# Gated block: spatial mixing, causal convolution, embedding gate, RMS norms

A Trainium2 kernel in raw Bass, and a series of changes to it. Each change is traced through the code, then its result is given.

The kernel walks the sequence in blocks of 512 tokens, and each block runs 46 weight units. Sync loads a unit into one of two `w_raw` slots, scalar writes its float32r high part to `w_hi`, and vector (gpsimd for the first two units) writes the remainder to `w_lo`. Tensor forms three products per pair into six `acc` PSUM banks, while two `small` banks hold transposes and the token mixing. Scalar and vector drain those banks for gates, convolution and norms, and vector computes each reciprocal root by integer seed and Newton steps. Counting semaphores order everything; `wait_bank` drops a wait only where `w_lo_ready` already proves that the earlier bank was read.

## The inputs

The reference program's inputs, by name, type and shape:

~~~text
x: float32 [1, 2048, 1024]
p: float32 [1, 1, 2048, 256]
norm_g: float32 [1, 1024]
w_in: float32 [1, 1024, 3584]
ln_v_g: float32 [1, 512]
ln_v_b: float32 [1, 512]
w_s: float32 [1, 4, 128, 128]
b_s: float32 [1, 4, 128]
conv_w: float32 [1, 512, 3]
w_out: float32 [1, 1024, 1024]
ple_norm_g: float32 [1, 1024]
w_ple_gate: float32 [1, 1024, 1024]
w_ple_proj: float32 [1, 256, 1024]
final_g: float32 [1024]
~~~

## The kernel

This version passes the check below.

~~~python
from contextlib import ExitStack
import concourse.bass as bass
from concourse import mybir
P = 128
HALF = 512
F32 = mybir.dt.float32
F32R = mybir.dt.float32r
I32 = mybir.dt.int32
BF16 = mybir.dt.bfloat16
ALU = mybir.AluOpType
ACT = mybir.ActivationFunctionType
EPS = 1e-6
RSQRT_MAGIC = 0x5F3759DF
NEWTON_ROUNDS = 3
V0, T0, O0, G0, UNITS = 0, 4, 28, 36, 46
Q = 4 * UNITS
PARTS = ("z_a", "u", "h", "gate_c", "gate_b", "z_b")
O_CHUNKS = ((4, 5), (6, 7), (0, 1), (2, 3))
def unit_kind(u):
    if u < T0:
        return "V", 0, u
    if u < O0:
        return "T", (u - T0) // 6, (u - T0) % 6
    if u < G0:
        return "O", (u - O0) // 4, (u - O0) % 4
    half, part = divmod(u - G0, 5)
    return ("P", half, 0) if part == 0 else ("G", half, part - 1)
READERS = (["act"] * 4 + ["dve", "dve", "act", "dve", "dve", "dve"] * 4 + ["dve"] * 8 + ["act"] * 16)
ACC_BANKS = 6
ACT_READS = READERS.count("act")
DVE_READS = READERS.count("dve")
def acc_index(u, tile):
    kind, a, part = unit_kind(u)
    if kind == "V":
        return tile
    if kind == "T":
        return u
    if kind == "O":
        return 28 + 4 * a + tile
    return 36 + 8 * a + (4 if kind == "G" else 0) + tile
def bank_of(n):
    return (n if n < 8 else n + 2) % ACC_BANKS
def unit_of(n):
    return max(u for u in range(UNITS) if n in (acc_index(u, 0), acc_index(u, 3)) or acc_index(u, 0) < n < acc_index(u, 3))
def reads_through(n):
    return READERS[:n + 1].count(READERS[n])
READ_FIRST = (32, 36, 46)
JOBS_AFTER = {
    27: [("mix", 0, 0), ("mix", 1, 0)],
    28: [("mix", 2, 0), ("mix", 3, 0)],
    29: [("xt", 0, 0), ("xt", 0, 1)],
    30: [("pt", 0, 0), ("pt", 1, 0)],
    31: [("xt", 1, 0), ("xt", 1, 1)],
    32: [("x1t", 0, 0), ("x1t", 1, 0)],
    33: [("x1t", 2, 0), ("x1t", 3, 0)],
    36: [("x1t", 0, 1), ("x1t", 1, 1)],
    37: [("x1t", 2, 1), ("x1t", 3, 1)],
    41: [("xt", 2, 0), ("xt", 2, 1)],
    42: [("xt", 3, 0), ("xt", 3, 1)],
}
JOBS = sum(len(v) for v in JOBS_AFTER.values())
PRO_JOBS = 10
def jobs_of(last):
    return [(u, job) for u in sorted(JOBS_AFTER) for job in JOBS_AFTER[u] if not (last and job[0] == "xt")]
def build(nc, x, p, norm_g, w_in, ln_v_g, ln_v_b, w_s, b_s, conv_w, w_out, ple_norm_g, w_ple_gate,
          w_ple_proj, final_g, out):
    _, seq, d = x.shape
    width = ln_v_g.shape[1]
    heads, chunk = b_s.shape[1], b_s.shape[2]
    ple = p.shape[3]
    KC = d // P
    TILES = HALF // P
    BLOCKS = seq // HALF
    KP = ple // P
    assert (KC, TILES, heads, chunk, width, KP) == (8, 4, 4, P, HALF, 2)
    COLUMN0 = {"u": 0, "v": width, "z_a": 2 * width, "h": 3 * width, "gate_b": 4 * width,
               "gate_c": 5 * width, "z_b": 6 * width}
    x_tiles = x[0].rearrange("(b i p) d -> b i p d", i=TILES, p=P)
    x_block = x[0].rearrange("(b i p) d -> b p i d", i=TILES, p=P)
    p_block = p[0, 0].rearrange("(b i p) c -> b p i c", i=TILES, p=P)
    out_tiles = out[0].rearrange("(b i p) d -> b i p d", i=TILES, p=P)
    w_in_k = w_in[0].rearrange("(k p) n -> p k n", p=P)
    w_out_k = w_out[0].rearrange("(k p) n -> p k n", p=P)
    w_gate_k = w_ple_gate[0].rearrange("(k p) n -> p k n", p=P)
    w_proj_k = w_ple_proj[0].rearrange("(k p) n -> p k n", p=P)
    with ExitStack() as ctx:
        def sb(name, shape, dt):
            return ctx.enter_context(nc.sbuf_tensor(name, shape, dt))
        def sem(name):
            return ctx.enter_context(nc.semaphore(name))
        hn_hi = sb("hn_hi", [P, KC, HALF], F32R)
        hn_lo = sb("hn_lo", [P, KC, HALF], F32R)
        mix_hi = sb("mix_hi", [P, KC, HALF], F32R)
        mix_lo = sb("mix_lo", [P, KC, HALF], F32R)
        x1_hi = sb("x1_hi", [P, KC, HALF], F32R)
        x1_lo = sb("x1_lo", [P, KC, HALF], F32R)
        pt_hi = sb("pt_hi", [P, KP, HALF], F32R)
        pt_lo = sb("pt_lo", [P, KP, HALF], F32R)
        wst_hi = sb("wst_hi", [P, heads, P], F32R)
        wst_lo = sb("wst_lo", [P, heads, P], F32R)
        w_hi = sb("w_hi", [P, 2, 2 * HALF], F32R)
        w_lo = sb("w_lo", [P, 2, 2 * HALF], F32R)
        ones_r = sb("ones_r", [P, P], F32R)
        w_raw = sb("w_raw", [P, 2, 2 * HALF], F32)
        x_in = sb("x_in", [P, 2, d], F32)
        x_res = sb("x_res", [P, TILES, d], F32)
        norm_b = sb("norm_b", [P, d], F32)
        final_b = sb("final_b", [P, d], F32)
        uz = sb("uz", [P, TILES, HALF], F32)
        v_raw = sb("v_raw", [P, TILES, HALF], F32)
        mix_add = sb("mix_add", [P, heads, P], F32)
        p_nat = sb("p_nat", [P, TILES, ple], F32)
        ident = sb("ident", [P, P], F32)
        xc = sb("xc", [P, HALF + 2], F32)
        xc_tail = sb("xc_tail", [P, heads, 2], F32)
        conv = sb("conv", [P, HALF], F32)
        h_copy = sb("h_copy", [P, HALF], F32)
        gate = sb("gate", [P, 2, HALF], F32)
        branch = sb("branch", [P, 2, HALF], F32)
        square = sb("square", [P, d], BF16)
        ln_g_c = sb("ln_g_c", [P, heads], F32)
        ln_b_c = sb("ln_b_c", [P, heads], F32)
        conv_c = sb("conv_c", [P, heads, 3], F32)
        ple_c = sb("ple_c", [P, KC], F32)
        bn = sb("bn", [P, TILES, 6], F32)
        mean_var = sb("mean_var", [P, TILES, 2], F32)
        sums = sb("sums", [P, 16], F32)
        var = sb("var", [P, 16], F32)
        shifted = sb("shifted", [P, 16], I32)
        rstd = sb("rstd", [P, 16], F32)
        newton = sb("newton", [P, 16], F32)
        warm = sb("warm", [P, 2], F32)
        C_V, C_X, C_X1, C_X2 = 0, 4, 8, 12
        acc = ctx.enter_context(nc.psum_tensor("acc", [P, ACC_BANKS, HALF], F32))
        small = ctx.enter_context(nc.psum_tensor("small", [P, 2, HALF], F32))
        w_landed = [sem("w_landed0"), sem("w_landed1")]
        x_first_landed = [sem(f"x_first_landed{i}") for i in range(TILES)]
        x_in_landed = [sem("x_in_landed0"), sem("x_in_landed1")]
        x_res_landed = sem("x_res_landed")
        p_landed = sem("p_landed")
        norm_landed = sem("norm_landed")
        const_landed = sem("const_landed")
        w_s_landed = sem("w_s_landed")
        out_stored = sem("out_stored")
        quarters = sem("quarters")
        mix_done = sem("mix_done")
        xt_done = sem("xt_done")
        pt_done = sem("pt_done")
        x1t_done = sem("x1t_done")
        wst_done = sem("wst_done")
        w_hi_ready = sem("w_hi_ready")
        acc_read_act = sem("acc_read_act")
        sigmoid_ready = sem("sigmoid_ready")
        branch_hi_ready = sem("branch_hi_ready")
        v_hi_ready = sem("v_hi_ready")
        small_hi_ready = sem("small_hi_ready")
        squares_done = sem("squares_done")
        w_lo_ready = sem("w_lo_ready")
        acc_read_dve = sem("acc_read_dve")
        small_read = sem("small_read")
        v_norm_ready = sem("v_norm_ready")
        v_lo_ready = sem("v_lo_ready")
        branch_ready = sem("branch_ready")
        branch_lo_ready = sem("branch_lo_ready")
        xn_ready = sem("xn_ready")
        x2_ready = sem("x2_ready")
        y_ready = sem("y_ready")
        rstd_ready = sem("rstd_ready")
        vec_step = sem("vec_step")
        ident_ready = sem("ident_ready")
        masked = sem("masked")
        pool_set = sem("pool_set")
        VEC_PRO, VEC_BLOCK = 23, 92
        EVENTS_PRO, EVENTS = 2, 5
        block = ctx.enter_context(nc.Block())
        def w_source(u):
            kind, a, part = unit_kind(u % UNITS)
            if kind == "V":
                return w_in_k[:, 2 * part:2 * part + 2, COLUMN0["v"]:COLUMN0["v"] + HALF]
            if kind == "T":
                c = COLUMN0[PARTS[part]] + a * P
                return w_in_k[:, :, c:c + P]
            cols = slice(a * HALF, (a + 1) * HALF)
            if kind == "O":
                k = O_CHUNKS[part][0]
                return w_out_k[:, k:k + 2, cols]
            if kind == "P":
                return w_proj_k[:, :, cols]
            return w_gate_k[:, 2 * part:2 * part + 2, cols]
        def w_view(t, u):
            k = KC if unit_kind(u % UNITS)[0] == "T" else 2
            return t[:, u % 2, :].rearrange("p (k n) -> p k n", k=k)
        def quarter(b, u, tile=3):
            return b * Q + 4 * u + tile + 1
        def event(b, e):
            return b * EVENTS + EVENTS_PRO + e + 1
        def over_blocks(eng, body):
            with eng.Fori(0, BLOCKS - 1) as b:
                body(b, False)
            body(BLOCKS - 1, True)
        @block.sync
        def _(sp):
            def load_w(b, u):
                if not (isinstance(b, int) and b == 0 and u < 2):
                    sp.wait_ge(w_lo_ready, b * UNITS + u - 1)
                sp.dma_start(w_view(w_raw, u), w_source(u)).then_inc(w_landed[u % 2], 16)
            sp.sem_inc(out_stored, 16 * TILES)
            for i in range(TILES):
                sp.dma_start(x_res[:, i, :], x_tiles[0, i]).then_inc(x_first_landed[i], 16)
                if i == 1:
                    sp.dma_start(norm_b[:, :], norm_g[0:1, :].to_broadcast([P, d])).then_inc(norm_landed, 16)
            load_w(0, 0)
            load_w(0, 1)
            sp.dma_start(uz[:, 0, :].rearrange("t (h s) -> t h s", h=heads),
                         w_s[0].rearrange("h t s -> t h s")).then_inc(w_s_landed, 16)
            sp.dma_start(uz[:, 1, :], b_s.rearrange("l h t -> l (h t)").to_broadcast([P, heads * P])).then_inc(const_landed, 16)
            load_w(0, 2)
            with nc.allow_non_contiguous_dma(reason="a few hundred parameters, once"):
                sp.dma_start(ln_g_c[:, :], ln_v_g[0].rearrange("(h p) -> p h", p=P)).then_inc(const_landed, 16)
                sp.dma_start(ln_b_c[:, :], ln_v_b[0].rearrange("(h p) -> p h", p=P)).then_inc(const_landed, 16)
                sp.dma_start(conv_c[:, :, :], conv_w[0].rearrange("(h p) k -> p h k", p=P)).then_inc(const_landed, 16)
                sp.dma_start(ple_c[:, :], ple_norm_g[0].rearrange("(k p) -> p k", p=P)).then_inc(const_landed, 16)
            load_w(0, 3)
            sp.dma_start(final_b[:, :], final_g.rearrange("(l n) -> l n", l=1).to_broadcast([P, d])).then_inc(const_landed, 16)
            for u in range(4, 8):
                load_w(0, u)
            def body(b, last):
                for u in range(8, UNITS if last else UNITS + 8):
                    load_w(b, u)
                    if u == 12:
                        sp.wait_ge(out_stored, (b + 1) * (16 * TILES))
                        sp.wait_ge(xt_done, b * 8 + 8)
                        sp.dma_start(x_res[:, :, :], x_block[b]).then_inc(x_res_landed, 16)
                        sp.dma_start(p_nat[:, :, :], p_block[b]).then_inc(p_landed, 16)
                    if u == 8 and not last:
                        for i in (0, 1):
                            sp.wait_ge(xt_done, b * 8 + 6 + 2 * i)
                            sp.dma_start(x_in[:, i, :], x_tiles[b + 1, i]).then_inc(x_in_landed[i], 16)
                    if u in (31, 33) and not last:
                        i = 2 if u == 31 else 3
                        sp.wait_ge(xt_done, b * 8 + 8 + 2 * (i - 1))
                        sp.dma_start(x_in[:, i % 2, :], x_tiles[b + 1, i]).then_inc(x_in_landed[i % 2], 16)
                for i in range(TILES):
                    sp.wait_ge(y_ready, b * TILES + i + 1)
                    sp.dma_start(out_tiles[b, i], x_res[:, i, :]).then_inc(out_stored, 16)
            over_blocks(sp, body)
            sp.wait_ge(out_stored, (BLOCKS + 1) * TILES * 16)
        @block.gpsimd
        def _(pool):
            pool.memset(warm[:, 0:1], 0.0).then_inc(pool_set, 1)
            pool.memset(ident[:, :], 0.0).then_inc(pool_set, 1)
            pool.memset(xc_tail[:, :, :], 0.0).then_inc(pool_set, 1)
            pool.wait_ge(pool_set, 3)
            pool.affine_select(out=ident[:, :], in_=ident[:, :], compare_op=ALU.not_equal, fill=1.0, base=0,
                               pattern=[[-1, P]], channel_multiplier=1).then_inc(ident_ready, 1)
            for u in (0, 1):
                pool.wait_ge(w_hi_ready, u + 1)
                pool.tensor_tensor(w_lo[:, u, :], w_raw[:, u, :], w_hi[:, u, :].bitcast(F32),
                                   ALU.subtract).then_inc(w_lo_ready, 1)
            pool.wait_ge(w_s_landed, 16)
            wsn = uz[:, 0, :].rearrange("t (h s) -> t h s", h=heads)
            pool.affine_select(out=wsn, in_=wsn, compare_op=ALU.is_ge, fill=0.0, base=0,
                               pattern=[[0, heads], [-1, P]], channel_multiplier=1).then_inc(masked, 1)
        @block.tensor
        def _(pe):
            def product(ps, left_hi, left_lo, right_hi, right_lo, first, last):
                pe.matmul(ps, left_hi, right_hi, start=first, stop=False)
                pe.matmul(ps, left_hi, right_lo, start=False, stop=False)
                return pe.matmul(ps, left_lo, right_hi, start=False, stop=last)
            def wait_bank(b, u, n):
                before = [m for m in range(n) if bank_of(m) == bank_of(n)]
                if before:
                    m = before[-1]
                    if unit_of(m) <= u - 3:
                        return
                    if READERS[m] == "act":
                        pe.wait_ge(acc_read_act, b * ACT_READS + reads_through(m))
                    else:
                        pe.wait_ge(acc_read_dve, b * DVE_READS + reads_through(m))
                    return
                m = max(m for m in range(len(READERS)) if bank_of(m) == bank_of(n))
                if unit_of(m) > UNITS + u - 3 and not (isinstance(b, int) and b == 0):
                    pe.wait_ge(acc_read_act, b * ACT_READS + reads_through(m) - ACT_READS)
            def unit(b, u, tiles=range(TILES)):
                kind, a, part = unit_kind(u)
                pe.wait_ge(w_lo_ready, b * UNITS + u + 1)
                hi, lo = w_view(w_hi, u), w_view(w_lo, u)
                if kind == "T":
                    n = acc_index(u, 0)
                    wait_bank(b, u, n)
                    for k in range(KC):
                        ins = product(acc[:, bank_of(n), :], hi[:, k, :], lo[:, k, :],
                                      hn_hi[:, k, :], hn_lo[:, k, :], k == 0, k == KC - 1)
                        if k % 2:
                            ins.then_inc(quarters, 1)
                    return
                left_hi, left_lo, k0, first, last = {
                    "V": (hn_hi, hn_lo, 2 * part, part == 0, part == 3),
                    "O": (mix_hi, mix_lo, O_CHUNKS[part][0], part == 0, part == 3),
                    "P": (pt_hi, pt_lo, 0, True, True),
                    "G": (x1_hi, x1_lo, 2 * part, part == 0, part == 3),
                }[kind]
                for i in tiles:
                    n = acc_index(u, i)
                    if first:
                        wait_bank(b, u, n)
                    for kk in range(2):
                        k, t = k0 + kk, slice(i * P, (i + 1) * P)
                        ins = product(acc[:, bank_of(n), :], left_hi[:, k, t], left_lo[:, k, t],
                                      hi[:, kk, :], lo[:, kk, :], first and kk == 0, last and kk == 1)
                    ins.then_inc(quarters, 1)
            def transposes(bank, sources, done):
                for n, s in enumerate(sources):
                    ins = pe.transpose(small[:, bank, n * P:(n + 1) * P], s, ident[:, :])
                ins.then_inc(done, 1)
            def first_xt(i):
                pe.wait_ge(xn_ready, i + 1)
                for half in range(2):
                    if i:
                        pe.wait_ge(small_read, 2 * i + half - 1)
                    transposes(half, [x_res[:, i, (4 * half + k) * P:(4 * half + k + 1) * P] for k in range(4)], xt_done)
            def first_v(i):
                pe.wait_ge(small_read, 2 * i + 2)
                unit(0, 0, (i,))
            pe.wait_ge(ident_ready, 1)
            first_xt(0)
            first_xt(1)
            first_v(0)
            first_xt(2)
            first_v(1)
            first_xt(3)
            first_v(2)
            pe.wait_ge(masked, 1)
            pe.wait_ge(small_read, 7)
            transposes(0, [uz[:, 0, h * P:(h + 1) * P] for h in range(heads)], wst_done)
            first_v(3)
            pe.wait_ge(small_read, 9)
            pe.matmul(small[:, 1, :], ones_r[:, :], wst_hi[:, :, :], start=True, stop=False)
            pe.matmul(small[:, 1, :], ones_r[:, :], wst_lo[:, :, :], start=False, stop=True).then_inc(wst_done, 1)
            def body(b, last):
                index = {job: n for n, (_, job) in enumerate(jobs_of(last))}
                def small_count(job):
                    return b * JOBS + PRO_JOBS + index[job] + 1
                for u in range(1, UNITS if last else UNITS + 1):
                    if u == UNITS:
                        pe.wait_ge(small_read, b * JOBS + PRO_JOBS + JOBS)
                        unit(b + 1, 0)
                        continue
                    kind, a, part = unit_kind(u)
                    if kind == "O" and a == 0:
                        pe.wait_ge(branch_lo_ready, b * 8 + 2 * (part + 1))
                    if kind == "P" and a == 0:
                        pe.wait_ge(small_read, small_count(("pt", 1, 0)))
                    if kind == "G" and a == 0 and part in (0, 2):
                        pe.wait_ge(small_read, small_count(("x1t", 3, part // 2)))
                    unit(b, u)
                    for job in JOBS_AFTER.get(u, ()):
                        if job not in index:
                            continue
                        what, i, half = job
                        n = index[job]
                        pe.wait_ge(small_read, b * JOBS + PRO_JOBS + n - 1)
                        if what == "mix":
                            pe.wait_ge(v_lo_ready, b * TILES + TILES)
                            for c in range(TILES):
                                hs = slice(i * P, (i + 1) * P)
                                ins = product(small[:, n % 2, c * P:(c + 1) * P], x1_hi[:, c, hs], x1_lo[:, c, hs],
                                              wst_hi[:, i, :], wst_lo[:, i, :], True, True)
                            ins.then_inc(mix_done, 1)
                        elif what == "xt":
                            pe.wait_ge(xn_ready, b * TILES + TILES + i + 1)
                            xt_bank = n % 2
                            transposes(xt_bank, [x_in[:, i % 2, (4 * half + k) * P:(4 * half + k + 1) * P]
                                                 for k in range(4)], xt_done)
                        elif what == "pt":
                            pe.wait_ge(p_landed, b * 16 + 16)
                            transposes(n % 2, [p_nat[:, t, i * P:(i + 1) * P] for t in range(TILES)], pt_done)
                        else:
                            pe.wait_ge(acc_read_dve, b * DVE_READS + reads_through(28 + 4 * half + i))
                            transposes(n % 2, [x_res[:, i, (4 * half + k) * P:(4 * half + k + 1) * P]
                                               for k in range(4)], x1t_done)
            over_blocks(pe, body)
        @block.scalar
        def _(act):
            def sigmoid_table():
                act.activation(warm[:, 1:2], warm[:, 0:1], ACT.Sigmoid)
            def split_hi(b, u):
                act.wait_ge(w_landed[u % 2], (b * (UNITS // 2) + u // 2 + 1) * 16)
                if not (isinstance(b, int) and b == 0 and u < 2):
                    act.wait_ge(quarters, b * Q + 4 * (u - 1))
                if unit_kind(u % UNITS)[0] == "G":
                    k = 2 * unit_kind(u)[2]
                    for kk in range(2):
                        ins = act.activation(w_view(w_hi, u)[:, kk, :], w_view(w_raw, u)[:, kk, :], ACT.Copy,
                                             scale=ple_c[:, k + kk:k + kk + 1])
                else:
                    ins = act.activation(w_hi[:, u % 2, :], w_raw[:, u % 2, :], ACT.Copy)
                ins.then_inc(w_hi_ready, 1)
            def squares(source, col, done):
                if done is not None:
                    act.wait_ge(squares_done, done)
                act.activation(square[:, :], source, ACT.Square, accum_out=sums[:, col:col + 1]).then_inc(squares_done, 1)
            def x2_squares(b, last, i):
                act.wait_ge(x2_ready, b * 8 + 4 + i + 1)
                squares(x_res[:, i, :], C_X2 + i, b * 12 + 4 + (4 if last else 8) + i)
            def small_hi(bank, target):
                k = target.shape[1]
                act.activation(target, small[:, bank, :].rearrange("p (k n) -> p k n", k=k),
                               ACT.Copy).then_inc(small_hi_ready, 1)
            def hn_part(t, i, half):
                return t[:, 4 * half:4 * half + 4, i * P:(i + 1) * P]
            act.wait_ge(pool_set, 1)
            sigmoid_table()
            for i in range(TILES):
                act.wait_ge(x_first_landed[i], 16)
                squares(x_res[:, i, :], C_X + i, i or None)
            split_hi(0, 0)
            for i in range(TILES):
                for half in range(2):
                    act.wait_ge(xt_done, 2 * i + half + 1)
                    small_hi(half, hn_part(hn_hi, i, half))
                if i == 1:
                    split_hi(0, 1)
            act.wait_ge(wst_done, 1)
            small_hi(0, wst_hi[:, :, :])
            for u in range(2, 5):
                split_hi(0, u)
            PRO_HI, HI_JOBS = 9, JOBS - heads
            def body(b, last):
                jobs = jobs_of(last)
                sigmoid_table()
                for slot in range(4, 50):
                    if slot not in READ_FIRST and (not last or slot + 1 < UNITS):
                        split_hi(b, slot + 1)
                    kind, a, part = unit_kind(slot - 1) if slot <= UNITS else ("end", 0, 0)
                    if slot == 4:
                        for i in range(TILES):
                            act.wait_ge(quarters, quarter(b, 3, i))
                            act.activation(v_raw[:, i, :], acc[:, bank_of(acc_index(3, i)), :], ACT.Copy).then_inc(acc_read_act, 1)
                    if kind == "T":
                        bank = acc[:, bank_of(acc_index(slot - 1, 0)), :]
                        what = PARTS[part]
                        if what in ("z_a", "z_b"):
                            g = 0 if what == "z_a" else 1
                            act.wait_ge(quarters, quarter(b, slot - 1))
                            if a:
                                if g == 0:
                                    act.wait_ge(acc_read_dve, b * DVE_READS + 5 * (a - 1) + 2)
                                else:
                                    act.wait_ge(branch_ready, b * 8 + a)
                            act.activation(gate[:, g, :], bank, ACT.Sigmoid).then_inc(sigmoid_ready, 1)
                        if what == "u":
                            act.wait_ge(v_norm_ready, b * TILES + a + 1)
                            act.activation(x1_hi[:, a, :], v_raw[:, a, :], ACT.Copy).then_inc(v_hi_ready, 1)
                        if what == "h":
                            act.wait_ge(quarters, quarter(b, slot - 1))
                            if a:
                                act.wait_ge(acc_read_dve, b * DVE_READS + 5 * (a - 1) + 3)
                            act.activation(h_copy[:, :], bank, ACT.Copy).then_inc(acc_read_act, 1)
                        if what == "z_b":
                            act.wait_ge(branch_ready, b * 8 + a + 1)
                            act.activation(mix_hi[:, 4 + a, :], branch[:, a % 2, :], ACT.Copy).then_inc(branch_hi_ready, 1)
                    if kind == "P":
                        for i in range(TILES):
                            act.wait_ge(quarters, quarter(b, slot - 1, i))
                            act.activation((uz, v_raw)[a][:, i, :], acc[:, bank_of(acc_index(slot - 1, i)), :],
                                           ACT.Copy).then_inc(acc_read_act, 1)
                    if kind == "G" and part == 3:
                        if a == 0:
                            act.wait_ge(rstd_ready, event(b, 1 if last else 3))
                        for i in range(TILES):
                            act.wait_ge(quarters, quarter(b, slot - 1, i))
                            if 4 * a + i >= 2:
                                act.wait_ge(x2_ready, b * 8 + 4 * a + i - 1)
                            act.activation(gate[:, i % 2, :], acc[:, bank_of(acc_index(slot - 1, i)), :],
                                           ACT.Sigmoid, scale=rstd[:, C_X1 + i:C_X1 + i + 1]).then_inc(acc_read_act, 1)
                            if last and a and i:
                                x2_squares(b, last, i - 1)
                    if slot in READ_FIRST and (not last or slot + 1 < UNITS):
                        split_hi(b, slot + 1)
                    for n, (u, (what, i, half)) in enumerate(jobs):
                        if u != slot - 1:
                            continue
                        if what == "mix":
                            act.wait_ge(branch_ready, b * 8 + 4 + i + 1)
                            act.activation(mix_hi[:, i, :], branch[:, i % 2, :], ACT.Copy).then_inc(branch_hi_ready, 1)
                        elif what == "xt":
                            act.wait_ge(xt_done, b * 8 + 8 + 2 * i + half + 1)
                            small_hi(n % 2, hn_part(hn_hi, i, half))
                        elif what == "pt":
                            act.wait_ge(pt_done, b * KP + i + 1)
                            small_hi(n % 2, pt_hi[:, i:i + 1, :])
                        else:
                            act.wait_ge(x1t_done, b * 8 + 4 * half + i + 1)
                            small_hi(n % 2, hn_part(x1_hi, i, half))
                    if slot == 10 and not last:
                        for i in (0, 1):
                            act.wait_ge(x_in_landed[i], (b * 2 + 1) * 16)
                            squares(x_in[:, i, :], C_X + i, b * 12 + 4 + i)
                    if slot == 34 and not last:
                        for i in (2, 3):
                            act.wait_ge(x_in_landed[i % 2], (b * 2 + 2) * 16)
                            squares(x_in[:, i % 2, :], C_X + i, b * 12 + 4 + i)
                    if slot in (38, 39):
                        for i in ((0, 1) if slot == 38 else (2, 3)):
                            act.wait_ge(acc_read_dve, b * DVE_READS + 25 + i)
                            squares(x_res[:, i, :], C_X1 + i, b * 12 + 4 + (0 if last else 4) + i)
                    if slot == 47:
                        for i in range(TILES - 1 if last else 0, TILES):
                            x2_squares(b, last, i)
            over_blocks(act, body)
        @block.vector
        def _(dve):
            steps = [0]
            def mark(ins):
                steps[0] += 1
                ins.then_inc(vec_step, 1)
            def step(b, ins):
                mark(ins)
                wait_steps(b)
            def wait_steps(b):
                if b is None:
                    dve.wait_ge(vec_step, steps[0])
                else:
                    dve.wait_ge(vec_step, b * VEC_BLOCK + VEC_PRO + steps[0])
            def split_lo(b, u):
                dve.wait_ge(w_hi_ready, b * UNITS + u + 1)
                if unit_kind(u % UNITS)[0] == "G":
                    k = 2 * unit_kind(u)[2]
                    for kk in range(2):
                        ins = dve.scalar_tensor_tensor(
                            out=w_view(w_lo, u)[:, kk, :], in0=w_view(w_raw, u)[:, kk, :],
                            scalar=ple_c[:, k + kk:k + kk + 1], in1=w_view(w_hi, u)[:, kk, :].bitcast(F32),
                            op0=ALU.mult, op1=ALU.subtract)
                else:
                    ins = dve.tensor_tensor(w_lo[:, u % 2, :], w_raw[:, u % 2, :],
                                            w_hi[:, u % 2, :].bitcast(F32), ALU.subtract)
                ins.then_inc(w_lo_ready, 1)
            def small_lo(bank, hi, lo):
                k = lo.shape[1]
                dve.tensor_tensor(lo, small[:, bank, :].rearrange("p (k n) -> p k n", k=k),
                                  hi.bitcast(F32), ALU.subtract).then_inc(small_read, 1)
            def hn_part(t, i, half):
                return t[:, 4 * half:4 * half + 4, i * P:(i + 1) * P]
            def mean_squares(b, c0, c1):
                step(b, dve.tensor_scalar(var[:, c0:c1], sums[:, c0:c1], 1.0 / d, EPS, ALU.mult, ALU.add))
            def rsqrt(b, c0, c1):
                y, v, t = (m[:, c0:c1] for m in (rstd, var, newton))
                step(b, dve.tensor_scalar(shifted[:, c0:c1], v.bitcast(I32), 1, None, ALU.logical_shift_right))
                step(b, dve.tensor_scalar(y.bitcast(I32), shifted[:, c0:c1], -1.0, float(RSQRT_MAGIC),
                                          ALU.mult, ALU.add))
                for r in range(NEWTON_ROUNDS):
                    step(b, dve.scalar_tensor_tensor(out=t, in0=y, scalar=-0.5, in1=y, op0=ALU.mult, op1=ALU.mult))
                    step(b, dve.tensor_tensor(t, t, v, ALU.mult))
                    ins = dve.scalar_tensor_tensor(out=y, in0=t, scalar=1.5, in1=y, op0=ALU.add, op1=ALU.mult)
                    if r < NEWTON_ROUNDS - 1:
                        step(b, ins)
                ins.then_inc(rstd_ready, 1)
            def normalise_x(tile, i):
                dve.scalar_tensor_tensor(out=tile, in0=tile, scalar=rstd[:, C_X + i:C_X + i + 1], in1=norm_b[:, :],
                                         op0=ALU.mult, op1=ALU.mult).then_inc(xn_ready, 1)
            def first_lo(i):
                for half in range(2):
                    dve.wait_ge(small_hi_ready, 2 * i + half + 1)
                    small_lo(half, hn_part(hn_hi, i, half), hn_part(hn_lo, i, half))
            step(None, dve.memset(ones_r[:, :].bitcast(F32), 1.0))
            for pair in range(2):
                c0 = C_X + 2 * pair
                dve.wait_ge(squares_done, 2 * pair + 2)
                mean_squares(None, c0, c0 + 2)
                rsqrt(None, c0, c0 + 2)
                if pair == 0:
                    dve.wait_ge(norm_landed, 16)
                    dve.wait_ge(rstd_ready, 1)
                    normalise_x(x_res[:, 0, :], 0)
                    normalise_x(x_res[:, 1, :], 1)
            dve.wait_ge(rstd_ready, 2)
            first_lo(0)
            normalise_x(x_res[:, 2, :], 2)
            first_lo(1)
            normalise_x(x_res[:, 3, :], 3)
            first_lo(2)
            first_lo(3)
            dve.wait_ge(w_lo_ready, 2)
            dve.wait_ge(small_hi_ready, 9)
            small_lo(0, wst_hi[:, :, :], wst_lo[:, :, :])
            for u in range(2, 5):
                split_lo(0, u)
                if u == 2:
                    dve.wait_ge(wst_done, 2)
                    dve.wait_ge(const_landed, 16 * 6)
                    for h in range(heads):
                        ins = dve.scalar_tensor_tensor(
                            out=mix_add[:, h, :], in0=small[:, 1, h * P:(h + 1) * P], scalar=ln_b_c[:, h:h + 1],
                            in1=uz[:, 1, h * P:(h + 1) * P], op0=ALU.mult, op1=ALU.add)
                    ins.then_inc(small_read, 1)
            assert steps[0] == VEC_PRO
            PRO_HI, HI_JOBS = 9, JOBS - heads
            def body(b, last):
                steps[0] = 0
                jobs = jobs_of(last)
                for slot in range(4, 50):
                    if slot not in READ_FIRST and (not last or slot + 1 < UNITS):
                        split_lo(b, slot + 1)
                    kind, a, part = unit_kind(slot - 1) if slot <= UNITS else ("end", 0, 0)
                    if slot == 4:
                        for i in range(TILES):
                            dve.wait_ge(acc_read_act, b * ACT_READS + i + 1)
                            if i:
                                wait_steps(b)
                            mark(dve.bn_stats(bn[:, i, :], v_raw[:, i, :]))
                            if i:
                                mark(dve.bn_aggr(mean_var[:, i - 1, :], bn[:, i - 1, :]))
                        wait_steps(b)
                        mark(dve.tensor_scalar(var[:, C_V:C_V + 3], mean_var[:, 0:3, 1], EPS, None, ALU.add))
                        mark(dve.bn_aggr(mean_var[:, 3, :], bn[:, 3, :]))
                        wait_steps(b)
                        step(b, dve.tensor_scalar(var[:, C_V + 3:C_V + 4], mean_var[:, 3:4, 1], EPS, None, ALU.add))
                        rsqrt(b, C_V, C_V + 4)
                    if kind == "T":
                        bank = acc[:, bank_of(acc_index(slot - 1, 0)), :]
                        reads = b * DVE_READS + 5 * a
                        what = PARTS[part]
                        dve.wait_ge(quarters, quarter(b, slot - 1)) if what != "h" else None
                        if what == "z_a":
                            dve.wait_ge(sigmoid_ready, b * 8 + 2 * a + 1)
                            dve.tensor_tensor(gate[:, 0, :], bank, gate[:, 0, :], ALU.mult).then_inc(acc_read_dve, 1)
                        if what == "u":
                            dve.wait_ge(acc_read_dve, reads + 1)
                            dve.tensor_tensor(uz[:, a, :], bank, gate[:, 0, :], ALU.mult).then_inc(acc_read_dve, 1)
                            if a == 0:
                                dve.wait_ge(rstd_ready, event(b, 0))
                            dve.tensor_scalar(v_raw[:, a, :], v_raw[:, a, :], mean_var[:, a, 0:1],
                                              rstd[:, C_V + a:C_V + a + 1], ALU.subtract, ALU.mult).then_inc(v_norm_ready, 1)
                            dve.wait_ge(v_norm_ready, b * TILES + a + 1)
                            dve.wait_ge(v_hi_ready, b * TILES + a + 1)
                            dve.tensor_tensor(x1_lo[:, a, :], v_raw[:, a, :], x1_hi[:, a, :].bitcast(F32),
                                              ALU.subtract).then_inc(v_lo_ready, 1)
                        if what == "gate_c":
                            step(b, dve.tensor_copy(xc[:, 0:2], xc_tail[:, a, :]))
                            dve.wait_ge(acc_read_act, b * ACT_READS + 4 + a + 1)
                            dve.tensor_tensor(xc[:, 2:], bank, h_copy[:, :], ALU.mult).then_inc(acc_read_dve, 1)
                            dve.wait_ge(acc_read_dve, reads + 3)
                            step(b, dve.tensor_scalar(conv[:, :], xc[:, 0:HALF], conv_c[:, a, 0:1], None, ALU.mult))
                            for k in (1, 2):
                                step(b, dve.scalar_tensor_tensor(out=conv[:, :], in0=xc[:, k:k + HALF],
                                                                 scalar=conv_c[:, a, k:k + 1], in1=conv[:, :],
                                                                 op0=ALU.mult, op1=ALU.add))
                            step(b, dve.tensor_copy(xc_tail[:, a, :], xc[:, HALF:HALF + 2]))
                        if what == "gate_b":
                            dve.tensor_tensor(conv[:, :], bank, conv[:, :], ALU.mult).then_inc(acc_read_dve, 1)
                        if what == "z_b":
                            dve.wait_ge(sigmoid_ready, b * 8 + 2 * a + 2)
                            dve.tensor_tensor(gate[:, 1, :], bank, gate[:, 1, :], ALU.mult).then_inc(acc_read_dve, 1)
                            dve.wait_ge(acc_read_dve, reads + 5)
                            dve.tensor_tensor(branch[:, a % 2, :], gate[:, 1, :], conv[:, :], ALU.mult).then_inc(branch_ready, 1)
                            dve.wait_ge(branch_ready, b * 8 + a + 1)
                            dve.wait_ge(branch_hi_ready, b * 8 + a + 1)
                            dve.tensor_tensor(mix_lo[:, 4 + a, :], branch[:, a % 2, :], mix_hi[:, 4 + a, :].bitcast(F32),
                                              ALU.subtract).then_inc(branch_lo_ready, 1)
                    if kind == "O" and part == 3:
                        if a == 0:
                            dve.wait_ge(x_res_landed, b * 16 + 16)
                        for i in range(TILES):
                            dve.wait_ge(quarters, quarter(b, slot - 1, i))
                            xh = x_res[:, i, a * HALF:(a + 1) * HALF]
                            dve.tensor_tensor(xh, acc[:, bank_of(acc_index(slot - 1, i)), :], xh, ALU.add).then_inc(acc_read_dve, 1)
                    if kind == "G" and part == 3:
                        for i in range(TILES):
                            dve.wait_ge(acc_read_act, b * ACT_READS + 12 + 8 * a + i + 1)
                            pp = (uz, v_raw)[a][:, i, :]
                            step(b, dve.tensor_tensor(pp, gate[:, i % 2, :], pp, ALU.mult))
                            xh = x_res[:, i, a * HALF:(a + 1) * HALF]
                            dve.tensor_tensor(xh, pp, xh, ALU.add).then_inc(x2_ready, 1)
                    if slot in READ_FIRST and (not last or slot + 1 < UNITS):
                        split_lo(b, slot + 1)
                    hi_jobs = 0
                    for n, (u, (what, i, half)) in enumerate(jobs):
                        if u == slot - 1:
                            if what == "mix":
                                br = branch[:, i % 2, :]
                                dve.wait_ge(mix_done, b * heads + i + 1)
                                dve.scalar_tensor_tensor(
                                    out=br.rearrange("p (c t) -> p c t", c=TILES),
                                    in0=small[:, n % 2, :].rearrange("p (c t) -> p c t", c=TILES),
                                    scalar=ln_g_c[:, i:i + 1],
                                    in1=mix_add[:, i:i + 1, :].to_broadcast([P, TILES, P]),
                                    op0=ALU.mult, op1=ALU.add).then_inc(small_read, 1)
                                dve.wait_ge(small_read, b * JOBS + PRO_JOBS + n + 1)
                                dve.tensor_tensor(br, br, uz[:, i, :], ALU.mult).then_inc(branch_ready, 1)
                                dve.wait_ge(branch_ready, b * 8 + 4 + i + 1)
                                dve.wait_ge(branch_hi_ready, b * 8 + 4 + i + 1)
                                dve.tensor_tensor(mix_lo[:, i, :], br, mix_hi[:, i, :].bitcast(F32),
                                                  ALU.subtract).then_inc(branch_lo_ready, 1)
                            else:
                                dve.wait_ge(small_hi_ready, b * HI_JOBS + PRO_HI + hi_jobs + 1)
                                if what == "pt":
                                    small_lo(n % 2, pt_hi[:, i:i + 1, :], pt_lo[:, i:i + 1, :])
                                else:
                                    th, tl = (hn_hi, hn_lo) if what == "xt" else (x1_hi, x1_lo)
                                    small_lo(n % 2, hn_part(th, i, half), hn_part(tl, i, half))
                        if what != "mix":
                            hi_jobs += 1
                    if not last:
                        if slot in (11, 35):
                            c0 = C_X if slot == 11 else C_X + 2
                            dve.wait_ge(squares_done, b * 12 + 4 + (2 if slot == 11 else 4))
                            mean_squares(b, c0, c0 + 2)
                            rsqrt(b, c0, c0 + 2)
                        for i in {17: (0,), 23: (1,), 39: (2,), 40: (3,)}.get(slot, ()):
                            if i in (0, 2):
                                dve.wait_ge(rstd_ready, event(b, 1 + i // 2))
                            normalise_x(x_in[:, i % 2, :], i)
                    if slot == 40:
                        dve.wait_ge(squares_done, b * 12 + 4 + (4 if last else 8))
                        mean_squares(b, C_X1, C_X1 + 4)
                        rsqrt(b, C_X1, C_X1 + 4)
                    if slot == 47:
                        dve.wait_ge(squares_done, b * 12 + 4 + (8 if last else 12))
                        mean_squares(b, C_X2, C_X2 + 4)
                        rsqrt(b, C_X2, C_X2 + 4)
                    if slot == 49:
                        dve.wait_ge(rstd_ready, event(b, 2 if last else 4))
                        for i in range(TILES):
                            dve.scalar_tensor_tensor(out=x_res[:, i, :], in0=x_res[:, i, :],
                                                     scalar=rstd[:, C_X2 + i:C_X2 + i + 1], in1=final_b[:, :],
                                                     op0=ALU.mult, op1=ALU.mult).then_inc(y_ready, 1)
                if not last:
                    assert steps[0] == VEC_BLOCK, steps[0]
            over_blocks(dve, body)
_INS = ["x", "p", "norm_g", "w_in", "ln_v_g", "ln_v_b", "w_s", "b_s", "conv_w", "w_out", "ple_norm_g",
        "w_ple_gate", "w_ple_proj", "final_g"]
def kernel(**inputs):
    import numpy as _np
    import concourse.bacc as _bacc
    from concourse import mybir as _mybir
    from concourse.bass_utils import run_bass_kernel_spmd as _run
    nc = _bacc.Bacc("TRN2", target_bir_lowering=False, num_devices=1)
    arrays, args = {}, []
    for name in _INS:
        a = _np.ascontiguousarray(inputs[name])
        arrays[f"in_{name}_dram"] = a
        args.append(nc.dram_tensor(f"in_{name}_dram", a.shape, _mybir.dt.from_np(a.dtype), kind="ExternalInput").ap())
    out = nc.dram_tensor("out_dram", inputs["x"].shape, _mybir.dt.float32, kind="ExternalOutput").ap()
    build(nc, *args, out)
    r = _run(nc, [arrays], core_ids=[0])
    return r.results[0]["out_dram"]
~~~

## The check

Each version is built for the chip and then run in the instruction-level simulator with its race detector on. The run must end, and the outputs must be finite and agree with the reference within bounds. A version can fail by a data race (a PSUM bank conflict among them), a semaphore race, a deadlock, NaN or inf, wrong values, a read of memory that it has not written, or a refusal by the build. The simulator fills memory that was never written with NaN and refuses most reads of bytes that still belong to an earlier tile.

## Change 1, to the kernel above

~~~diff
--- before.py
+++ after.py
@@ -588,7 +588,7 @@
                 split_lo(0, u)
                 if u == 2:
                     dve.wait_ge(wst_done, 2)
-                    dve.wait_ge(const_landed, 16 * 6)
+                    dve.wait_ge(const_landed, 16 * 7)
                     for h in range(heads):
                         ins = dve.scalar_tensor_tensor(
                             out=mix_add[:, h, :], in0=small[:, 1, h * P:(h + 1) * P], scalar=ln_b_c[:, h:h + 1],
~~~

The vector engine's prologue wait on const_landed, ahead of the mix_add computation, rises from 16 * 6 to 16 * 7. Two things are to be checked: whether the DMAs that increment const_landed add up to at least 112, and whether sync can issue all of them without a w_lo_ready count that the vector engine produces only after this wait.

Six transfers carry `.then_inc(const_landed, 16)`: those into `uz[:, 1, :]`, `ln_g_c`, `ln_b_c`, `conv_c`, `ple_c` and `final_b`. The load of `w_s` into `uz[:, 0, :]` increments `w_s_landed` instead. None of the six is inside a loop, so const_landed ends at 6 × 16 = 96, while the vector engine now asks for 112.

The last of the six, `final_b`, is issued behind `load_w(0, 3)`, which waits for w_lo_ready at 2. gpsimd's loop over `(0, 1)` supplies both counts without the vector wait. All six land, and the wait remains 16 short.

The vector engine stops there after `split_lo(0, 2)`, with w_lo_ready at 3. Sync's `load_w(0, 5)` needs 4, so w_landed[1] stays at 32. Scalar stops in the split of unit 5, which needs 48. Tensor stops at unit 3, which needs w_lo_ready at 4. That fourth count is `split_lo(0, 3)`, which stands behind the vector wait, so these four engines are held.

Verdict: it deadlocks.

Result: the version deadlocked.

~~~text
DeadlockException: Deadlock detected!
simulate(): machine quiescent with 46 timeline(s) still parked — deadlock:
  core 0 I-4429: parked on SemWait { wait: SyncWait { sync_type: semaphore, id: 111, ant_name: Some("const_landed"), wait_mode: sem_ge_imm, wait_value: Some(112), wait_reg: None }, receive_overhead_ns: 7 }
  core 0 I-4430: parked on DeviceAcquire { device: Engine { engine: DVE, component: WAIT_STAGE }, role: OTHER, parts: DeviceParts { mask: 65535, mode: 0 } }
  core 0 I-4431: parked on DeviceAcquire { device: Engine { engine: DVE, component: WAIT_STAGE }, role: OTHER, parts: DeviceParts { mask: 65535, mode: 0 } }
  core 0 I-4432: parked on DeviceAcquire { device: Engine { engine: DVE, component: WAIT_STAGE }, role: OTHER, parts: DeviceParts { mask: 65535, mode: 0 } }
[cut]
~~~

## Change 2, to the kernel above

~~~diff
--- before.py
+++ after.py
@@ -140,7 +140,6 @@
         p_landed = sem("p_landed")
         norm_landed = sem("norm_landed")
         const_landed = sem("const_landed")
-        w_s_landed = sem("w_s_landed")
         out_stored = sem("out_stored")
         quarters = sem("quarters")
         mix_done = sem("mix_done")
@@ -212,7 +211,7 @@
             load_w(0, 0)
             load_w(0, 1)
             sp.dma_start(uz[:, 0, :].rearrange("t (h s) -> t h s", h=heads),
-                         w_s[0].rearrange("h t s -> t h s")).then_inc(w_s_landed, 16)
+                         w_s[0].rearrange("h t s -> t h s")).then_inc(const_landed, 16)
             sp.dma_start(uz[:, 1, :], b_s.rearrange("l h t -> l (h t)").to_broadcast([P, heads * P])).then_inc(const_landed, 16)
             load_w(0, 2)
             with nc.allow_non_contiguous_dma(reason="a few hundred parameters, once"):
@@ -257,7 +256,7 @@
                 pool.wait_ge(w_hi_ready, u + 1)
                 pool.tensor_tensor(w_lo[:, u, :], w_raw[:, u, :], w_hi[:, u, :].bitcast(F32),
                                    ALU.subtract).then_inc(w_lo_ready, 1)
-            pool.wait_ge(w_s_landed, 16)
+            pool.wait_ge(const_landed, 16 * 7)
             wsn = uz[:, 0, :].rearrange("t (h s) -> t h s", h=heads)
             pool.affine_select(out=wsn, in_=wsn, compare_op=ALU.is_ge, fill=0.0, base=0,
                                pattern=[[0, heads], [-1, P]], channel_multiplier=1).then_inc(masked, 1)
@@ -501,8 +500,8 @@
                         for i in (2, 3):
                             act.wait_ge(x_in_landed[i % 2], (b * 2 + 2) * 16)
                             squares(x_in[:, i % 2, :], C_X + i, b * 12 + 4 + i)
-                    if slot in (38, 39):
-                        for i in ((0, 1) if slot == 38 else (2, 3)):
+                    if slot == 37:
+                        for i in range(TILES):
                             act.wait_ge(acc_read_dve, b * DVE_READS + 25 + i)
                             squares(x_res[:, i, :], C_X1 + i, b * 12 + 4 + (0 if last else 4) + i)
                     if slot == 47:
@@ -588,7 +587,7 @@
                 split_lo(0, u)
                 if u == 2:
                     dve.wait_ge(wst_done, 2)
-                    dve.wait_ge(const_landed, 16 * 6)
+                    dve.wait_ge(const_landed, 16 * 7)
                     for h in range(heads):
                         ins = dve.scalar_tensor_tensor(
                             out=mix_add[:, h, :], in0=small[:, 1, h * P:(h + 1) * P], scalar=ln_b_c[:, h:h + 1],
@@ -707,11 +706,11 @@
                             dve.wait_ge(squares_done, b * 12 + 4 + (2 if slot == 11 else 4))
                             mean_squares(b, c0, c0 + 2)
                             rsqrt(b, c0, c0 + 2)
-                        for i in {17: (0,), 23: (1,), 39: (2,), 40: (3,)}.get(slot, ()):
+                        for i in {17: (0,), 23: (1,), 40: (2, 3)}.get(slot, ()):
                             if i in (0, 2):
                                 dve.wait_ge(rstd_ready, event(b, 1 + i // 2))
                             normalise_x(x_in[:, i % 2, :], i)
-                    if slot == 40:
+                    if slot == 39:
                         dve.wait_ge(squares_done, b * 12 + 4 + (4 if last else 8))
                         mean_squares(b, C_X1, C_X1 + 4)
                         rsqrt(b, C_X1, C_X1 + 4)
~~~

The w_s load now counts on const_landed, awaited at 16 * 7 by gpsimd and vector, and the C_X1 squares, their rsqrt and normalise_x for tile 2 change slots. Two things are to be checked: whether all seven const_landed loads can be issued before anything behind either wait is needed, and whether each rstd_ready and squares_done count still stands for the columns its reader uses.

Seven loads now add 16 each to const_landed, 112 in all. The `w_s` and `b_s` loads precede `load_w(0, 2)`, four parameter loads follow it, and `final_b` follows `load_w(0, 3)`. Those two weight loads wait for w_lo_ready at 1 and 2, which gpsimd adds before its own `pool.wait_ge(const_landed, 16 * 7)`. gpsimd needs `split_hi(0, 0)` and `split_hi(0, 1)`; the second follows xt_done 4, which `first_xt(0)` and `first_xt(1)` give without `masked`. So 112 is reached, and it covers both rows of `uz`.

Outside the last block, squares_done grows by 2 in slot 10, 2 in slot 34 and 4 in slot 37. The C_X1 rsqrt in slot 39 waits for `b * 12 + 4` plus 8, or plus 4 in the last block, which runs neither slot 10's nor slot 34's squares. The rsqrt order stays slots 4, 11, 35, 39, 47. Hence `event(b, 2)` names C_X + 2 for slot 40's tiles, and scalar's `event(b, 3)` names C_X1. In the last block C_X1 is event 1.

Verdict: it passes the check.

Result: the version passed the check.

## Change 3, on top of change 2

~~~diff
--- before.py
+++ after.py
@@ -207,8 +207,8 @@
             for i in range(TILES):
                 sp.dma_start(x_res[:, i, :], x_tiles[0, i]).then_inc(x_first_landed[i], 16)
                 if i == 1:
+                    load_w(0, 0)
                     sp.dma_start(norm_b[:, :], norm_g[0:1, :].to_broadcast([P, d])).then_inc(norm_landed, 16)
-            load_w(0, 0)
             load_w(0, 1)
             sp.dma_start(uz[:, 0, :].rearrange("t (h s) -> t h s", h=heads),
                          w_s[0].rearrange("h t s -> t h s")).then_inc(const_landed, 16)
@@ -270,7 +270,7 @@
                 before = [m for m in range(n) if bank_of(m) == bank_of(n)]
                 if before:
                     m = before[-1]
-                    if unit_of(m) <= u - 3:
+                    if unit_of(m) <= u - 2:
                         return
                     if READERS[m] == "act":
                         pe.wait_ge(acc_read_act, b * ACT_READS + reads_through(m))
@@ -278,7 +278,7 @@
                         pe.wait_ge(acc_read_dve, b * DVE_READS + reads_through(m))
                     return
                 m = max(m for m in range(len(READERS)) if bank_of(m) == bank_of(n))
-                if unit_of(m) > UNITS + u - 3 and not (isinstance(b, int) and b == 0):
+                if unit_of(m) > UNITS + u - 2 and not (isinstance(b, int) and b == 0):
                     pe.wait_ge(acc_read_act, b * ACT_READS + reads_through(m) - ACT_READS)
             def unit(b, u, tiles=range(TILES)):
                 kind, a, part = unit_kind(u)
@@ -329,10 +329,9 @@
             first_v(1)
             first_xt(3)
             first_v(2)
+            first_v(3)
             pe.wait_ge(masked, 1)
-            pe.wait_ge(small_read, 7)
             transposes(0, [uz[:, 0, h * P:(h + 1) * P] for h in range(heads)], wst_done)
-            first_v(3)
             pe.wait_ge(small_read, 9)
             pe.matmul(small[:, 1, :], ones_r[:, :], wst_hi[:, :, :], start=True, stop=False)
             pe.matmul(small[:, 1, :], ones_r[:, :], wst_lo[:, :, :], start=False, stop=True).then_inc(wst_done, 1)
@@ -399,9 +398,6 @@
                 if done is not None:
                     act.wait_ge(squares_done, done)
                 act.activation(square[:, :], source, ACT.Square, accum_out=sums[:, col:col + 1]).then_inc(squares_done, 1)
-            def x2_squares(b, last, i):
-                act.wait_ge(x2_ready, b * 8 + 4 + i + 1)
-                squares(x_res[:, i, :], C_X2 + i, b * 12 + 4 + (4 if last else 8) + i)
             def small_hi(bank, target):
                 k = target.shape[1]
                 act.activation(target, small[:, bank, :].rearrange("p (k n) -> p k n", k=k),
@@ -413,13 +409,12 @@
             for i in range(TILES):
                 act.wait_ge(x_first_landed[i], 16)
                 squares(x_res[:, i, :], C_X + i, i or None)
-            split_hi(0, 0)
+                if i % 2:
+                    split_hi(0, i // 2)
             for i in range(TILES):
                 for half in range(2):
                     act.wait_ge(xt_done, 2 * i + half + 1)
                     small_hi(half, hn_part(hn_hi, i, half))
-                if i == 1:
-                    split_hi(0, 1)
             act.wait_ge(wst_done, 1)
             small_hi(0, wst_hi[:, :, :])
             for u in range(2, 5):
@@ -473,8 +468,6 @@
                                 act.wait_ge(x2_ready, b * 8 + 4 * a + i - 1)
                             act.activation(gate[:, i % 2, :], acc[:, bank_of(acc_index(slot - 1, i)), :],
                                            ACT.Sigmoid, scale=rstd[:, C_X1 + i:C_X1 + i + 1]).then_inc(acc_read_act, 1)
-                            if last and a and i:
-                                x2_squares(b, last, i - 1)
                     if slot in READ_FIRST and (not last or slot + 1 < UNITS):
                         split_hi(b, slot + 1)
                     for n, (u, (what, i, half)) in enumerate(jobs):
@@ -505,8 +498,9 @@
                             act.wait_ge(acc_read_dve, b * DVE_READS + 25 + i)
                             squares(x_res[:, i, :], C_X1 + i, b * 12 + 4 + (0 if last else 4) + i)
                     if slot == 47:
-                        for i in range(TILES - 1 if last else 0, TILES):
-                            x2_squares(b, last, i)
+                        for i in range(TILES):
+                            act.wait_ge(x2_ready, b * 8 + 4 + i + 1)
+                            squares(x_res[:, i, :], C_X2 + i, b * 12 + 4 + (4 if last else 8) + i)
             over_blocks(act, body)
         @block.vector
         def _(dve):
@@ -570,16 +564,14 @@
                 rsqrt(None, c0, c0 + 2)
                 if pair == 0:
                     dve.wait_ge(norm_landed, 16)
-                    dve.wait_ge(rstd_ready, 1)
-                    normalise_x(x_res[:, 0, :], 0)
-                    normalise_x(x_res[:, 1, :], 1)
-            dve.wait_ge(rstd_ready, 2)
-            first_lo(0)
-            normalise_x(x_res[:, 2, :], 2)
-            first_lo(1)
-            normalise_x(x_res[:, 3, :], 3)
-            first_lo(2)
-            first_lo(3)
+                dve.wait_ge(rstd_ready, pair + 1)
+                normalise_x(x_res[:, 2 * pair, :], 2 * pair)
+                normalise_x(x_res[:, 2 * pair + 1, :], 2 * pair + 1)
+                first_lo(2 * pair)
+                if pair:
+                    first_lo(3)
+                else:
+                    first_lo(1)
             dve.wait_ge(w_lo_ready, 2)
             dve.wait_ge(small_hi_ready, 9)
             small_lo(0, wst_hi[:, :, :], wst_lo[:, :, :])
@@ -706,11 +698,11 @@
                             dve.wait_ge(squares_done, b * 12 + 4 + (2 if slot == 11 else 4))
                             mean_squares(b, c0, c0 + 2)
                             rsqrt(b, c0, c0 + 2)
-                        for i in {17: (0,), 23: (1,), 40: (2, 3)}.get(slot, ()):
+                        for i in {17: (0,), 23: (1,), 39: (2,), 40: (3,)}.get(slot, ()):
                             if i in (0, 2):
                                 dve.wait_ge(rstd_ready, event(b, 1 + i // 2))
                             normalise_x(x_in[:, i % 2, :], i)
-                    if slot == 39:
+                    if slot == 38:
                         dve.wait_ge(squares_done, b * 12 + 4 + (4 if last else 8))
                         mean_squares(b, C_X1, C_X1 + 4)
                         rsqrt(b, C_X1, C_X1 + 4)
~~~

Prologue work is reordered, x2_squares is folded into slot 47, the C_X1 rsqrt moves to slot 38, and wait_bank skips its wait for readers two units back instead of three. Two things are to be checked: whether unit's w_lo_ready wait implies that unit u - 2's acc bank has been read, and whether first_v(3) orders the wst transposes after the last reads of small bank 0.

In a slot, scalar and vector run the split of unit slot + 1 before they read unit slot - 1, except in READ_FIRST slots 32, 36 and 46. Unit u is split in slot u - 1, so its w_lo_ready wait proves reads through unit u - 3. Slot 36 extends that to u - 2 for unit 37. Unit 42 is split in slot 41, which is not listed.

Tile 0 of unit 42 has acc index 48, in bank 50 % 6 = 2. The previous index in bank 2 is 42, tile 2 of unit 40, and `unit_of(m) <= u - 2` reads 40 <= 40, so wait_bank returns. Unit 41's waits reach only indices 40 and 41. Scalar's Sigmoid of index 42 also waits for x2_ready, while tensor may already write bank 2.

`first_v(3)` waits for small_read 8, and the last bank 0 read is count 7, so the transposes are ordered. The unordered pair on bank 2 is the collision that the Trainium skill's PSUM page describes.

Verdict: it fails with a data race.

Result: the version failed with a data race.

~~~text
PsumBankConflict: PSUM bank conflict (core 0): Activation READ(acc) and the earlier PE WRITE(acc) both use PSUM bank 2, partitions 0-31, and nothing orders them: the earlier instruction is PE instruction #1164 and engine Activation is only synchronized with PE instructions through #1126. Two engines may not access one 2048-byte PSUM bank within the same 32-partition quadrant at the same time, reads included and whether or not their bytes overlap (here partitions 0-127 on PE and 0-127 on Activation): the bank is one single-ported RAM per partition and the hardware does not arbitrate. On trn2 the NEFF runs to completion and NRT reports TRAINIUM_NC_ERROR_TYPE_PSUM_COLLISION (NRT_EXEC_COMPLETED_WITH_ERR, code 1004), a colliding read can return corrupted data and a colliding Activation or DVE write is mostly dropped; measured for every pairing of a PE write, an Activation read or write and a DVE read or write in one block, clean across quadrants and across banks. Order the two with a semaphore wait, or put them on different banks. (neuron-cc's scheduler fences such pairs, in a pass concourse does not run; Tile serializes the accesses to each PSUM bank.)
[cut]
~~~

## Change 4, on top of change 2

~~~diff
--- before.py
+++ after.py
@@ -207,8 +207,8 @@
             for i in range(TILES):
                 sp.dma_start(x_res[:, i, :], x_tiles[0, i]).then_inc(x_first_landed[i], 16)
                 if i == 1:
+                    load_w(0, 0)
                     sp.dma_start(norm_b[:, :], norm_g[0:1, :].to_broadcast([P, d])).then_inc(norm_landed, 16)
-            load_w(0, 0)
             load_w(0, 1)
             sp.dma_start(uz[:, 0, :].rearrange("t (h s) -> t h s", h=heads),
                          w_s[0].rearrange("h t s -> t h s")).then_inc(const_landed, 16)
@@ -329,10 +329,9 @@
             first_v(1)
             first_xt(3)
             first_v(2)
+            first_v(3)
             pe.wait_ge(masked, 1)
-            pe.wait_ge(small_read, 7)
             transposes(0, [uz[:, 0, h * P:(h + 1) * P] for h in range(heads)], wst_done)
-            first_v(3)
             pe.wait_ge(small_read, 9)
             pe.matmul(small[:, 1, :], ones_r[:, :], wst_hi[:, :, :], start=True, stop=False)
             pe.matmul(small[:, 1, :], ones_r[:, :], wst_lo[:, :, :], start=False, stop=True).then_inc(wst_done, 1)
@@ -399,9 +398,6 @@
                 if done is not None:
                     act.wait_ge(squares_done, done)
                 act.activation(square[:, :], source, ACT.Square, accum_out=sums[:, col:col + 1]).then_inc(squares_done, 1)
-            def x2_squares(b, last, i):
-                act.wait_ge(x2_ready, b * 8 + 4 + i + 1)
-                squares(x_res[:, i, :], C_X2 + i, b * 12 + 4 + (4 if last else 8) + i)
             def small_hi(bank, target):
                 k = target.shape[1]
                 act.activation(target, small[:, bank, :].rearrange("p (k n) -> p k n", k=k),
@@ -413,13 +409,12 @@
             for i in range(TILES):
                 act.wait_ge(x_first_landed[i], 16)
                 squares(x_res[:, i, :], C_X + i, i or None)
-            split_hi(0, 0)
+                if i % 2:
+                    split_hi(0, i // 2)
             for i in range(TILES):
                 for half in range(2):
                     act.wait_ge(xt_done, 2 * i + half + 1)
                     small_hi(half, hn_part(hn_hi, i, half))
-                if i == 1:
-                    split_hi(0, 1)
             act.wait_ge(wst_done, 1)
             small_hi(0, wst_hi[:, :, :])
             for u in range(2, 5):
@@ -473,8 +468,6 @@
                                 act.wait_ge(x2_ready, b * 8 + 4 * a + i - 1)
                             act.activation(gate[:, i % 2, :], acc[:, bank_of(acc_index(slot - 1, i)), :],
                                            ACT.Sigmoid, scale=rstd[:, C_X1 + i:C_X1 + i + 1]).then_inc(acc_read_act, 1)
-                            if last and a and i:
-                                x2_squares(b, last, i - 1)
                     if slot in READ_FIRST and (not last or slot + 1 < UNITS):
                         split_hi(b, slot + 1)
                     for n, (u, (what, i, half)) in enumerate(jobs):
@@ -505,8 +498,9 @@
                             act.wait_ge(acc_read_dve, b * DVE_READS + 25 + i)
                             squares(x_res[:, i, :], C_X1 + i, b * 12 + 4 + (0 if last else 4) + i)
                     if slot == 47:
-                        for i in range(TILES - 1 if last else 0, TILES):
-                            x2_squares(b, last, i)
+                        for i in range(TILES):
+                            act.wait_ge(x2_ready, b * 8 + 4 + i + 1)
+                            squares(x_res[:, i, :], C_X2 + i, b * 12 + 4 + (4 if last else 8) + i)
             over_blocks(act, body)
         @block.vector
         def _(dve):
@@ -570,16 +564,14 @@
                 rsqrt(None, c0, c0 + 2)
                 if pair == 0:
                     dve.wait_ge(norm_landed, 16)
-                    dve.wait_ge(rstd_ready, 1)
-                    normalise_x(x_res[:, 0, :], 0)
-                    normalise_x(x_res[:, 1, :], 1)
-            dve.wait_ge(rstd_ready, 2)
-            first_lo(0)
-            normalise_x(x_res[:, 2, :], 2)
-            first_lo(1)
-            normalise_x(x_res[:, 3, :], 3)
-            first_lo(2)
-            first_lo(3)
+                dve.wait_ge(rstd_ready, pair + 1)
+                normalise_x(x_res[:, 2 * pair, :], 2 * pair)
+                normalise_x(x_res[:, 2 * pair + 1, :], 2 * pair + 1)
+                first_lo(2 * pair)
+                if pair:
+                    first_lo(3)
+                else:
+                    first_lo(1)
             dve.wait_ge(w_lo_ready, 2)
             dve.wait_ge(small_hi_ready, 9)
             small_lo(0, wst_hi[:, :, :], wst_lo[:, :, :])
@@ -706,11 +698,11 @@
                             dve.wait_ge(squares_done, b * 12 + 4 + (2 if slot == 11 else 4))
                             mean_squares(b, c0, c0 + 2)
                             rsqrt(b, c0, c0 + 2)
-                        for i in {17: (0,), 23: (1,), 40: (2, 3)}.get(slot, ()):
+                        for i in {17: (0,), 23: (1,), 39: (2,), 40: (3,)}.get(slot, ()):
                             if i in (0, 2):
                                 dve.wait_ge(rstd_ready, event(b, 1 + i // 2))
                             normalise_x(x_in[:, i % 2, :], i)
-                    if slot == 39:
+                    if slot == 38:
                         dve.wait_ge(squares_done, b * 12 + 4 + (4 if last else 8))
                         mean_squares(b, C_X1, C_X1 + 4)
                         rsqrt(b, C_X1, C_X1 + 4)
~~~

Prologue loads, splits, normalise_x and first_lo calls are reordered, first_v(3) precedes the wst transposes, x2_squares is folded into slot 47, and the C_X1 rsqrt moves to slot 38. Two things are to be checked: whether the prologue waits among tensor, scalar, vector and gpsimd form no cycle, and whether first_v(3)'s small_read wait covers the removed wait before small bank 0 is overwritten.

Scalar now runs all four squares, `split_hi(0, 0)` and `split_hi(0, 1)` before its first xt_done wait; they need sync's x tiles and `load_w` 0 and 1, which sync issues without a wait. gpsimd then makes w_lo_ready 2, which frees the parameter loads, const_landed 112 and `masked`. Vector normalises tiles 0 and 1 after squares_done 2, so `first_xt(0)` runs. `first_lo(0)` gives small_read 2 for `first_xt(1)`, and `first_lo(1)` completes before tiles 2 and 3 are normalised. Each wait points to earlier work, so no circle forms.

`first_v(3)` waits for small_read `2 * i + 2` = 8. Bank 0's last read by vector, half 0 of `first_lo(3)`, is count 7, and that read waits for scalar's small_hi of the same half. The removed wait for 7 is covered before the transposes write bank 0.

With C_X1 in slot 38 the rsqrt order is 4, 11, 35, 38, 47, so every event number keeps its columns. Slot 47's four squares wait for x2_ready, which vector supplies in slot 46.

Verdict: it passes the check.

Result: the version passed the check.

## Change 5, on top of change 4

~~~diff
--- before.py
+++ after.py
@@ -693,14 +693,14 @@
                         if what != "mix":
                             hi_jobs += 1
                     if not last:
-                        if slot in (11, 35):
+                        if slot in (11, 39):
                             c0 = C_X if slot == 11 else C_X + 2
                             dve.wait_ge(squares_done, b * 12 + 4 + (2 if slot == 11 else 4))
                             mean_squares(b, c0, c0 + 2)
                             rsqrt(b, c0, c0 + 2)
-                        for i in {17: (0,), 23: (1,), 39: (2,), 40: (3,)}.get(slot, ()):
+                        for i in {17: (0,), 23: (1,), 40: (2, 3)}.get(slot, ()):
                             if i in (0, 2):
-                                dve.wait_ge(rstd_ready, event(b, 1 + i // 2))
+                                dve.wait_ge(rstd_ready, event(b, 1 + i))
                             normalise_x(x_in[:, i % 2, :], i)
                     if slot == 38:
                         dve.wait_ge(squares_done, b * 12 + 4 + (4 if last else 8))
~~~

The rsqrt for C_X + 2 moves from slot 35 to slot 39, behind the C_X1 rsqrt, and tiles 2 and 3 are both normalised in slot 40 after event(b, 1 + i). Two things are to be checked: whether event(b, 1 + i) names the rsqrt that wrote each tile's rstd column, and whether the scalar engine's event(b, 3) wait still guarantees the C_X1 columns of rstd.

Outside the last block the rsqrt calls stand in slots 4, 11, 38, 39 and 47, on C_V, C_X, C_X1, C_X + 2 and C_X2, and each adds one to rstd_ready. `event(b, e)` counts them from e = 0. For tile 0, `event(b, 1 + i)` is event 1, slot 11. For tile 2 it is event 3, slot 39. `rsqrt(b, c0, c0 + 2)` covers both columns of a pair in each instruction, so the wait ahead of tiles 0 and 2 also covers tiles 1 and 3. Slot 39's wait for squares_done at `b * 12 + 4` plus 4 covers the reads of `x_in` made in slot 34.

Scalar's wait for `event(b, 3)` needs four events, and C_X1 is the third of them, event 2. In the last block the C_X calls are skipped, so C_X1 is event 1, as `1 if last else 3` selects. Slot 40 supplies xn_ready for tensor's xt jobs after units 41 and 42; its own split needs quarters only through unit 39, so nothing waits in a circle.

Verdict: it passes the check.

Result: the version passed the check.
